# A change to a kernel

A Trainium2 kernel in raw Bass. Each change is traced through the code before it is run; then its result is given, and at the end why.

## The inputs

From the reference program:

~~~python
D_MODEL = 1024
BATCH = 1
SEQ = 256
DEPTH = 2
CTX_LEN = 256
GRID_W = 64
EPS = 1e-6
ADA_CHUNKS = 9
D_FF = 2816
FFN_RESIDUAL_WEIGHT = 0.5
D_MIX = D_MODEL
MLA_HEADS = 8
NOPE_DIM = 64
ROPE_DIM = 32
AXIS_DIM = ROPE_DIM // 2
QK_HEAD_DIM = NOPE_DIM + ROPE_DIM
V_HEAD_DIM = 64
Q_LORA = 384
KV_LORA = 256
ATT_WIDTH = MLA_HEADS * V_HEAD_DIM
ROPE_BASE = 10000.0
Q_BLOCK = 128
SG_GROUPS = 4
SG_GROUP_DIM = 64
SG_WIDTH = SG_GROUPS * SG_GROUP_DIM
CHUNK = 128
CONV_WIDTH = 256
CONV_K = 3
OFF_KV = Q_LORA
OFF_KPE = OFF_KV + KV_LORA
OFF_SG = OFF_KPE + ROPE_DIM
OFF_CONV = OFF_SG + 2 * SG_WIDTH
MIX_IN_DIM = OFF_CONV + 3 * CONV_WIDTH
HEAD_DIM = 64
D_MIX_2 = D_MODEL
D_MLSTM = D_MIX_2 // 2
D_NA = D_MIX_2 - D_MLSTM
H_MLSTM = D_MLSTM // HEAD_DIM
H_NA = D_NA // HEAD_DIM
N_GATE = 4 * H_MLSTM
D_IN = 4 * D_MLSTM + 3 * D_NA + N_GATE
MLSTM_CHUNK = 64
NA_ROWS_MAX = 8
NA_COLS = 16
D_FF_2 = 4 * D_MODEL
N_MOD = 6
F_BIAS_LO = 3.0
F_BIAS_HI = 6.0
_drawn_inputs = setup_inputs
def setup_inputs(seed=0):
    out = dict(first_inputs(seed))
    for name, value in second_inputs(seed + 1).items():
        if name != "x":
            out[name + "_2"] = value
    return out
def setup_inputs(seed=0):
    import zlib
    import numpy as np
    out = dict(_drawn_inputs(seed))
    spreads = {}
    factors = {'g_ffn1': 8.0,
     'g_mix': 5.236,
     'g_q_lat': 8.0,
     'g_kv_lat': 6.754,
     'g_q_head': 8.0,
     'g_k_head': 8.0,
     'g_sgu': 55.233,
     'b_spatial': 50.897,
     'g_out': 5.562,
     'g_ffn2': 8.0,
     'norm1_g_2': 6.916,
     'mlstm_norm_g_2': 64.0,
     'rpb_2': 50.088,
     'norm2_g_2': 4.84,
     'final_g_2': 8.116}
    for name, (base, spread) in spreads.items():
        noise = np.random.default_rng([zlib.crc32(name.encode()), seed]).standard_normal(out[name].shape)
        drawn = base * np.exp(spread * noise) if base else spread * noise
        out[name] = jnp.asarray(drawn.astype(out[name].dtype))
    for name, factor in factors.items():
        out[name] = (out[name] * factor).astype(out[name].dtype)
    return out
~~~

## The kernel

This version passes the check below. Parts that the changes do not touch are left out, as marked.

~~~python
from collections import namedtuple
from contextlib import ExitStack
import numpy as np
import concourse.bass as bass
from concourse import mybir
P = 128
D = 1024
DC = D // P
LAT, CTX = 256, 256
TOK = LAT + CTX
HALVES = ((0, LAT, 0), (LAT, TOK, 1))
EPS = 1e-6
GRID_W = 64
D_FF = 2816
PAIRS = D_FF // P
Q_LORA, KV_LORA, ROPE = 384, 256, 32
NOPE, QK, VD = 64, 96, 64
HEADS = 8
SG = 256
CONV = 256
QC, KC = Q_LORA // P, KV_LORA // P
# ... lines 22 to 24 left out
MC = D_MLP // P
HD = 64
HP = 4
CREDIT = 1
RING = 8
UNIT = 1024
# ... lines 31 to 33 left out
ATTN_BANK = 1
# ... lines 35 to 40 left out
ADA_BANKS = (5, 6)
FED_BANK = 7
FED_UP, FED_DOWN, FED_RING = 5, 2, 4
U_SWIGLU, U_DOWN = 2 * PAIRS, PAIRS
MIX_FM = QC + KC + 1 + 6 + 2
U_MIX = MIX_FM + 2
# ... lines 47 to 52 stand in the diff
SPAN = (slice(0, TOK), slice(0, TOK), slice(LAT, TOK), slice(LAT, TOK))
# ... lines 54 to 60 left out
    at, off = {}, 0
    def put(key, width):
        nonlocal off
        at[key] = (off, width)
# ... lines 65 to 79 left out
for _name, _w in (("ident", P), ("ones", P), ("rot1", P), ("cos1", LAT), ("sin1", LAT),
                  ("rot2", P), ("cos2", LAT), ("sin2", LAT), ("ada_sel", 8),
                  ("fed_sel", 8)):
    CONSTS[_name] = (_off, _w)
# ... lines 84 to 90 stand in the diff
                             "shifted", "which", "n", "src", "glu_end", "ada"), defaults=(None,) * 12 + (0,))
class NormSpec:
    pass
def make_plan():
# ... lines 95 to 99 left out
    def phase(kind, **more):
        adds = more.pop("adds")
        ph = Phase(kind=kind, at=Counts(**count), **more)
        for key, n in adds.items():
            count[key] += n
        plan.append(ph)
        return ph
    def norm(what, chunks, tokens, pieces, shifted, layer):
        n = chunks * pieces
        wide = ({"norm2": "mlp"}.get(what, what), layer) in SEVEN
        ada = plan[-1].ada if plan[-1].kind == "down7" else 0
        return phase("norm", what=what, chunks=chunks, tokens=tokens, pieces=pieces, shifted=shifted, layer=layer,
                     ada=ada, adds=dict(ada=ada, fed=ada, sq=chunks, sum=1, std=1, rstd=1, scaled=4 if wide else n, nout=n if shifted else 0))
    def swiglu(layer, which, tokens, ada):
        halves = tokens // LAT
        norm(which, DC, tokens, halves, True, layer)
        if (which, layer) in SEVEN:
# ... lines 117 to 127 left out
    for l in range(2):
        tokens = TOK if l == 0 else LAT
        halves = tokens // LAT
        tiles = tokens // P
        swiglu(l, "ffn1", TOK, 0 if l else FED_UP)
        norm("mix", DC, TOK, 2, True, l)
        phase("mix_in", layer=l, tokens=tokens, tiles=tiles,
              adds=dict(unit=U_MIX + 1, acc=MIX_FM + tiles, evac=MIX_FM + tiles))
        norm("q_lat", QC, tokens, 1, False, l)
        norm("kv_lat", KC, TOK, 1, False, l)
        phase("values", layer=l, tokens=tokens, adds=dict(values=4))
        phase("gating", layer=l, tokens=tokens, tiles=tiles, adds=dict(sg=1))
        norm("sg", 2, tokens, 1, False, l)
# ... lines 141 to 150 stand in the diff
        halves, tiles = tokens // LAT, tokens // P
        norm("norm1", DC, TOK, 2, True, l)
        phase("gates", layer=l, adds=dict(unit=1 + 2 * 4, gates=1))
        phase("pairs", layer=l, tokens=tokens, tiles=tiles, adds=dict(pair=HP, pairtile=2 * HP * tiles))
        phase("mix2", layer=l, which="mix2", tokens=tokens, n=U_OUT, adds=dict(unit=U_OUT, out=4, h=DC * halves))
        norm("norm2", DC, tokens, halves, True, l)
        if ("mlp", l) in SEVEN:
            phase("up7", layer=l, which="mlp", tokens=tokens, n=MC // 2,
                  adds=dict(unit=MC, glu=MC // 2, prep=MC // 2, comb=4, fold=MC // 2))
# ... lines 160 to 167 left out
PLAN, TOTAL = make_plan()
FED = [ph.at.ada - 1 + b for ph in PLAN if ph.kind in ("up7", "norm") for b in range(ph.ada)]
def build(nc, stream, fed_w, head_w, pair_m, pair_n, na_bias, sg_w, masks, consts, params, xT, ctxT, ctx2T, outT):
    units = TOTAL["unit"]
    with ExitStack() as ctx:
        def sb(name, shape):
            return ctx.enter_context(nc.sbuf_tensor(name, shape, F32))
        def sem(name):
            return ctx.enter_context(nc.semaphore(name))
        h = sb("h", [P, DC, TOK])
        xn = sb("xn", [P, DC, TOK])
        ring = sb("ring", [P, RING, UNIT])
# ... lines 180 to 186 left out
        eps = sb("eps", [P, 1])
        root_table = sb("root_table", [1, 1])
        sa = sb("sa", [P, 2, TOK])
        std = sb("std", [P, P])
        rstd = sb("rstd", [P, 3, P])
# ... lines 192 to 194 left out
        mix = sb("mix", [P, 6720])
        mix_at = [0]
        def carve(*shape):
            n = int(np.prod(shape))
            part = mix[:, mix_at[0]:mix_at[0] + n]
            mix_at[0] += n
            if len(shape) == 1:
                return part
            names = "abcd"[:len(shape)]
            return part.rearrange(f"p ({' '.join(names)}) -> p {' '.join(names)}",
                                  **{k: v for k, v in zip(names[1:], shape[1:])})
# ... lines 206 to 210 left out
        probs = sb("probs", [P, 2, TOK])
        probsT = sb("probsT", [P, 2, TOK])
        nmax = sb("nmax", [P, 4])
        rsum = sb("rsum", [P, 4])
        rinv = sb("rinv", [P, 4])
# ... lines 216 to 222 stand in the diff
        mix_at[0] = 0
        tri = carve(2, P)
        nabias = carve(2, 2, LAT)
# ... lines 226 to 232 left out
        PS = ctx.enter_context(nc.psum_tensor("PS", [P, 8, 512], F32))
        qlat, kvlat = arena[:, 0:3, :], arena[:, 3:5, :]
        cv = arena[:, 5:11, :]
        sgu = arena[:, 11:13, :]
        merged = arena[:, 13:21, :]
# ... lines 238 to 240 left out
        hval = arena[:, 25:29, :]
        hqk = arena[:, 29:31, :]
# ... lines 243 to 249 stand in the diff
        g_a = arena[0:64, 8, :]
# ... lines 251 to 268 left out
        ident, ones = const("ident"), const("ones")
        weights_in = [sem(f"weights_in{s}") for s in range(RING)]
        weights_used = sem("weights_used")
        params_in = sem("params_in")
        x_in = sem("x_in")
# ... lines 274 to 281 left out
        ada_done = sem("ada_done")
# ... lines 283 to 287 left out
        glu_done = sem("glu_done")
        out_ready = sem("out_ready")
        h_ready = sem("h_ready")
        norm_sq = sem("norm_sq")
        norm_sum = sem("norm_sum")
        norm_std = sem("norm_std")
        norm_rstd = sem("norm_rstd")
        norm_spread = sem("norm_spread")
        norm_scaled = sem("norm_scaled")
# ... lines 297 to 315 left out
        head_rotated = sem("head_rotated")
# ... lines 317 to 319 left out
        head_rope = sem("head_rope")
        score_ready = sem("score_ready")
        max_ready = sem("max_ready")
        exp_done = sem("exp_done")
        probs_turned = sem("probs_turned")
# ... lines 325 to 332 stand in the diff
        seven_comb = sem("seven_comb")
# ... lines 334 to 413 left out
        def beside(ph):
            i = PLAN.index(ph)
            return PLAN[i + 1:i + 8]
# ... lines 417 to 426 stand in the diff
        def unit_at(ph, j):
# ... lines 428 to 459 left out
        def out_bank(m):
            return (m + 4) % 8
# ... lines 462 to 467 left out
        def h_wait(eng, ph, c):
            if ph.at.h == 0:
                eng.wait_ge(x_in, 32)
            else:
                last = last_down(ph)
                eng.wait_ge(h_ready, last.at.h + (c + 1) * (last.tokens // LAT))
# ... lines 474 to 484 stand in the diff
            with sp.Fori(1, whole) as i:
                for s in range(RING):
                    sp.wait_ge(weights_used, i * RING + (s - RING + 2))
                    sp.dma_start(ring[:, s, :], stream[bass.ds(i * RING + s, 1)].rearrange("o p n -> p (o n)"))\
                        .then_inc(weights_in[s], 16)
            for u in range(whole * RING, units):
                sp.wait_ge(weights_used, u - RING + 2)
# ... lines 492 to 554 left out
        def _(pe):
            def unit_in(u0, j, i=0, rounds=1):
                u = u0 + j
                pe.wait_ge(weights_in[u % RING], i * (16 * rounds) + 16 * (u // RING + 1))
                return u % RING
# ... lines 560 to 591 left out
            def ada_turn(ph, block, i=0):
                banks = ADA_BANKS
                pe.wait_ge(ada_done, i + (ph.at.ada + block))
                pe.wait_ge(ada_row, i + (ph.at.ada + block + 1))
                for c in range(4):
                    m = pe.matmul(PS[:, banks[1], 8 * c:8 * c + 8], adarow[:, c * P:(c + 1) * P], const("ada_sel"),
# ... lines 598 to 611 stand in the diff
                if ph.ada:
                    pe.wait_ge(h_ready, ph.at.h)
                    fed_sum(ph, 0, 5, ph.at.ada)
                for n, q in enumerate(in_a_row(ph)):
                    pe.wait_ge(norm_rstd, q.at.rstd + 1)
# ... lines 617 to 630 stand in the diff
            def spread(src, bank, tokens):
                rows = tokens // 4
# ... lines 633 to 764 left out
            def mix2(ph):
# ... lines 766 to 769 left out
                for k in LATE_ROWS:
                    for m_ in range(DC):
                        m = mix2_row(ph, k, m_)
                        if k == 3:
                            if m_ in (0, 2, 4):
                                m.then_inc(weights_used, 1)
                        elif m_ % 2:
                            m.then_inc(out_ready, 1)
# ... lines 778 to 797 stand in the diff
                        m = pe.matmul(PS[:, out_bank(m_), 0:ph.tokens], ring[:, s, m_ * P:(m_ + 1) * P], rhs,
                                      start=isinstance(i, int) and k == 0, stop=True, skip_group_check=True)
                        if m_ == 0:
                            m.then_inc(weights_used, 1)
                        if m_ % 2:
                            m.then_inc(out_ready, 1)
# ... lines 804 to 871 left out
            def project(ph, p, j):
                if j == 0:
                    pe.wait_ge(headw_in, p * 16 + 16 * (ph.at.head + 1))
                src, n, o, cols = ((qlat, QC, 0, ph.tokens), (kvlat, KC, QC, TOK))[j]
                for k in range(n):
                    m = pe.matmul(PS[:, j, 0:cols], headw[:, (o + k) * P:(o + k + 1) * P], src[:, k, 0:cols],
                                  start=k == 0, stop=k == n - 1)
                m.then_inc(head_qk, 1)
# ... lines 880 to 897 left out
            def heads_before(ph):
                tiles, H0, T0 = ph.tiles, ph.at.head, ph.at.headtile
                def rotate(j, sem_):
                    pe.matmul(PS[:, 7 - j, 0:LAT], const("rot1"), qkraw[:, j, 0:LAT], start=True, stop=True)\
# ... lines 902 to 909 stand in the diff
                        for t in range(4 if j else tiles):
                            m = pe.matmul(PS[32 * t:32 * t + 32, j, 0:P], ones[:, 0:32],
                                          qkt[:, j, t * P:(t + 1) * P], start=True, stop=True)
                        m.then_inc(head_ss, 1)
                def spread_roots(p):
                    pe.wait_ge(head_rstd, p * 2 + (2 * H0 + 2))
                    for j in range(2):
                        m = spread(hrstd[:, j, :], j, TOK if j else ph.tokens)
                    m.then_inc(head_spread, 1)
                return rotate, sums, spread_roots
            def heads(ph):
                tiles, H0, T0 = ph.tiles, ph.at.head, ph.at.headtile
                rotate, sums, spread_roots = heads_before(ph)
                def scores(i, t):
                    keys = 0 if t < 2 else LAT
                    if t >= 2:
                        pe.wait_ge(exp_done, i * tiles + (T0 + t - 1))
# ... lines 927 to 993 stand in the diff
                    xn_in(ph, k)
                    m = pe.matmul(PS[:, 0, :], ring[:, s, k * P:(k + 1) * P], xn[:, k, :],
                                  start=k == 0, stop=k == DC - 1)
                    if k == 0:
                        m.then_inc(weights_used, 1)
                m.then_inc(gate_mm, 1)
                pe.wait_ge(ada_done, ph.at.ada)
# ... lines 1001 to 1055 left out
                def scores(i, t):
                    cols = SPAN[t]
                    for e in range(2):
                        r = slice(64 * e, 64 * e + 64)
                        keys = keys5[r, P:P + TOK] if t == 0 else keys5[r, cols]
                        pe.matmul(PS[:, pm_bank(2 * t + e), cols], qkraw[r, 0, t * P:(t + 1) * P], keys,
                                  start=True, stop=True).then_inc(pm_score, 1)
# ... lines 1063 to 1069 left out
                def turned(i, n, made, copied, turned_):
                    pe.wait_ge(made, i * per + (N0 + n + 1))
                    if n >= 1:
                        pe.wait_ge(copied, i * per + (N0 + n))
                    for k in range(4 - len(KEYS[n // 2]), 4):
                        m = pe.transpose(PS[:, 0, k * P:(k + 1) * P], probs[:, n % 2, k * P:(k + 1) * P], ident)
                    m.then_inc(turned_, 1)
# ... lines 1077 to 1125 left out
                    def beside(spot):
                        if not last:
                            mlstm_products(ph, i + 1, 3 * DC * spot // spots, 3 * DC * (spot + 1) // spots)
                            return
                        for k, m_ in rows[len(rows) * spot // spots:len(rows) * (spot + 1) // spots]:
                            m = mix2_row(after, k, m_)
                            if (k, m_) == rows[0]:
                                m.then_inc(weights_used, 1)
# ... lines 1134 to 1157 left out
            def mlp(ph):
                def eight(i, first):
                    for j in range(RING):
                        pe.wait_ge(relu_read, i * RING + (ph.at.silu + j - 3))
                        fm_unit(unit_in(ph.at.unit, j, i), j % 4, ph.tokens, ph if first and j == 0 else None)
                eight(0, True)
                with pe.Fori(1, MC // RING) as i:
                    eight(i, False)
            pe.wait_ge(setup_done, 1)
# ... lines 1167 to 1173 stand in the diff
        @block.scalar
        def _(act):
            chain = [0]
            def link(ins):
                chain[0] += 1
                ins.then_inc(act_chain, 1)
# ... lines 1180 to 1187 stand in the diff
                           ACT.Silu).then_inc(cond_ready, 1)
            def ada_copy(ph, block, i=0, bank=ADA_BANKS[0], row=0):
                act.wait_ge(ada_mm, i + (ph.at.ada + block))
                act.activation(adarow2[:, row, :], PS[:, bank, :], ACT.Copy).then_inc(ada_row, 1)
            def norm_copy(ph, c):
# ... lines 1193 to 1198 stand in the diff
                act.activation(squares(ph)[:, c, 0:ph.tokens], norm_spec(ph).src[:, c, 0:ph.tokens], ACT.Square)\
                    .then_inc(norm_sq, 1)
            def std_of(ph):
                s = norm_spec(ph)
                act.wait_ge(norm_sum, ph.at.sum + 1)
                if ph.at.rstd:
                    act.wait_ge(norm_rstd, ph.at.rstd)
# ... lines 1206 to 1212 stand in the diff
                link(act.activation(root_table[:, :], eps[0:1, :], ACT.Sqrt))
                if s.src is h and s.bank == 2 and last_down(ph).which == "mlp":
                    act.wait_ge(h_ready, ph.at.h)
                for c in range(ph.chunks):
                    if s.src is h:
# ... lines 1218 to 1223 stand in the diff
                            if cnd == 0:
                                norm_copy(ph, c)
                            act.wait_ge(norm_scaled, ph.at.scaled + 2 * cnd + c // 4 + 1)
# ... lines 1227 to 1352 left out
            def heads(ph):
                tiles, T0 = ph.tiles, ph.at.headtile
                raw, roots = heads_before(ph)
                def exps(i, t):
                    k = 0 if t < 2 else LAT
                    act.wait_ge(max_ready, i * tiles + (T0 + t + 1))
                    act.activation(probs[:, t % 2, k:TOK], PS[:, 2 + t % 2, k:TOK], ACT.Exp,
                                   bias=nmax[:, t:t + 1], accum_out=rsum[:, t:t + 1]).then_inc(exp_done, 1)
                def turned(i, t):
                    k = 0 if t < 2 else LAT
                    act.wait_ge(probs_turned, i * tiles + (T0 + t + 1))
# ... lines 1364 to 1369 stand in the diff
                        raw(i + 1)
                    turned(i, 0)
                    if not last:
                        roots(i + 1)
                    if tiles > 2:
# ... lines 1375 to 1395 stand in the diff
                o, _ = COLS[("b_gate", ph.layer)]
# ... lines 1397 to 1403 left out
            def pairs(ph):
# ... lines 1405 to 1516 left out
                weigh(0, 1)
# ... lines 1518 to 1525 stand in the diff
        @block.vector
        def _(dve):
            chain = [0, None, 0]
            def link(ins):
                chain[0] += 1
                ins.then_inc(dve_chain, 1)
                if chain[1] is None:
                    dve.wait_ge(dve_chain, chain[0])
                else:
                    dve.wait_ge(dve_chain, chain[1] * chain[2] + chain[0])
            def loop(i, per):
                chain[1], chain[2] = i, per
                return chain[0]
            def loop_end(start, times):
                assert chain[0] - start == chain[2], (chain[0] - start, chain[2])
                chain[0] = start + chain[2] * times
                chain[1] = None
# ... lines 1543 to 1555 left out
            def ada_add(ph, block, i=0, bank=ADA_BANKS[1]):
                ob, _ = COLS["b_ada"]
                first = ph.at.ada - 1 + block
                out = mod[:, bass.ds(i * 32 + 32 * first, 32)]
                bias = par[:, bass.ds(i * DC + (ob + DC * first), DC)]
                dve.wait_ge(ada_turned, i + (first + 1))
                tt(out.rearrange("p (h c j) -> p h c j", h=2, c=4),
                   PS[:, bank, 0:32].rearrange("p (c h j) -> p h c j", c=4, h=2),
# ... lines 1564 to 1569 stand in the diff
                s = norm_spec(ph)
                if ph.shifted:
                    dve.wait_ge(ada_done, s.blocks + 1)
                    if ph.at.scaled:
                        dve.wait_ge(norm_scaled, ph.at.scaled)
                    if ph.at.nout:
# ... lines 1576 to 1581 stand in the diff
                while PLAN[PLAN.index(ph) - 1 - place].kind == "norm":
                    place += 1
                dve.reciprocal(rstd[0:rows, place, :], std[0:rows, :]).then_inc(norm_rstd, 1)
                if before_seven(ph):
                    dve.wait_ge(norm_spread, ph.at.rstd + 1)
# ... lines 1587 to 1875 left out
            def heads_before(ph):
# ... lines 1877 to 1890 left out
                def normed(p):
# ... lines 1892 to 1894 left out
                    else:
                        tt(hqk[:, 0, 0:LAT], qkraw[:, 0, 0:LAT], PS[:, 0, 0:LAT], ALU.mult)
                        ins = tt(hqk[:, 1, :], qkraw[:, 1, :], PS[:, 1, :], ALU.mult)
                    ins.then_inc(head_rope, 1)
                return rope, roots, normed
            def heads(ph):
                tiles, T0 = ph.tiles, ph.at.headtile
                rope, roots, normed = heads_before(ph)
                def maxes(i, t):
                    k = 0 if t < 2 else LAT
# ... lines 1905 to 1938 stand in the diff
                dve.wait_ge(gate_mm, G + 1)
# ... lines 1940 to 2051 left out
            def mlp(ph):
                with dve.Fori(0, MC // RING) as i:
                    for j in range(RING):
                        dve.wait_ge(relu_read, i * RING + (ph.at.silu + j + 1))
# ... lines 2056 to 2068 stand in the diff
    return w.reshape(DC, P, m, P).transpose(2, 1, 0, 3).reshape(m, P, UNIT)
def unit_tm(w):
    n = w.shape[1]
    return w.reshape(DC * n // UNIT, UNIT // n, P, n).transpose(0, 2, 1, 3).reshape(-1, P, UNIT)
def unit_rows(w):
    return w.reshape(-1, P, UNIT)
def unit_seven(w):
    pairs = w.shape[0] // (2 * P)
# ... lines 2077 to 2090 left out
    axis = ROPE // 2
# ... lines 2092 to 2136 left out
def layout(x, c, ctx, c_ctx, w_ada, b_ada, g_ffn1, w_ffn1_in, w_ffn1_out, g_mix, w_mix_in, g_q_lat, w_q_up, g_kv_lat,
# ... lines 2138 to 2141 left out
    ada = np.concatenate([unit_ada(w_ada[0]), unit_ada(w_ada[1]), unit_ada(w_ada_2[0]), unit_ada(w_ada_2[1])])
# ... lines 2143 to 2152 left out
        pair_m.append(np.concatenate([fm[j] for j in (q_, k_, o_)], axis=2))
        pair_n.append(np.concatenate([fm[j] for j in (nq, nk)], axis=2))
        gate_units += [unit_tm(np.ascontiguousarray(w[v_])), unit_tm(np.ascontiguousarray(w[nv]))]
        na_bias.append(neighbour_bias(rpb_2[l]))
    parts = []
    for ph in PLAN:
# ... lines 2159 to 2164 left out
        if ph.kind == "up7":
            w = unit_fm(w_mlp1_2[l - 2] if ph.which == "mlp" else
                        interleaved((w_ffn1_in if ph.which == "ffn1" else w_ffn2_in)[l]))
            parts.append(w)
# ... lines 2169 to 2176 stand in the diff
            parts += [unit_fm(q), unit_fm(kv), unit_fm(padded(kpe, NOPE, P)),
# ... lines 2178 to 2197 left out
        np.repeat(b_spatial[l], 64, axis=0).reshape(2, P, P).transpose(1, 0, 2).reshape(P, 2 * P)], axis=1)
# ... lines 2199 to 2217 left out
    return dict(pair_m=np.concatenate(pair_m), pair_n=np.concatenate(pair_n), na_bias=np.concatenate(na_bias),
                masks=scan_masks(), stream=stream, fed_w=ada[FED].reshape(-1, P, UNIT), head_w=head_w.reshape(2 * HEADS, P, HW), sg_w=sg_w, consts=consts,
                params=params,
                xT=np.ascontiguousarray(x[0].T), ctxT=np.ascontiguousarray(ctx[0].T),
                ctx2T=np.ascontiguousarray(ctx_2[0].T))
# ... lines 2223 to 2232 left out
~~~

## The check

Each version is built for the chip and then run in the instruction-level simulator with its race detector on. The run must end, and the outputs must be finite and agree with the reference within bounds. A version can fail by a data race, a semaphore race, a deadlock, NaN or inf, wrong values, a read of memory that it has not written, or a refusal by the build. The simulator fills memory that was never written with NaN and refuses most reads of bytes that still belong to an earlier tile. The race detector takes semaphore waits and drains, with what follows from them, as order. Queue order serves between TensorE's matmuls and transposes, except in the row-tile case below; on another engine it does not order a compute instruction's write after an earlier compute instruction's read, whatever the distance. It also counts as data races, when nothing orders them, two engines on one PSUM bank and 32-partition quadrant, reads included; two matmuls from different row tiles of one tiling mode into one bank and quadrant; and two Pool instructions in which different Q7 cores both read or both write the same 16 partitions, the cores being counted from each operand's start partition. A wait on an engine's compute instruction covers its earlier compute instructions. Most reads of SBUF or PSUM bytes last written under another tensor's name are refused, padding included.

## Change 1, to the kernel above

~~~diff
--- before.py
+++ after.py
@@ -47,6 +47,8 @@
 FM_BEFORE, FM_BESIDE = QC + KC + 1, 8
 CV_ORDER = ((1, 0), (2, 0), (0, 0), (1, 1), (2, 1), (0, 1))
 U_OUT = DC
+MIX_FIRST = DC // 2
+FREE_TILES, THEN_TILES, ENDED_TILES, NORM_TILE = (4, 1, 2), (6, 7), (0, 3), 5
 EARLY_ROWS, LATE_ROWS = (0, 1, 2, 4, 5, 6), (3, 7)
 EARLY_TILES, NEXT_TILES, LAST_TILES = (6, 7), (2, 3, 4), (0, 5, 1)
 KEYS = ((1, 2, 3, 0), (0, 1, 2, 3), (2, 3), (2, 3))
@@ -84,7 +86,7 @@
     _off += _w
 N_CONSTS = _off
 COUNTED = ("unit", "acc", "evac", "silu", "glu", "out", "h", "sq", "sum", "std", "rstd", "scaled", "nout", "ada",
-           "sg", "head", "headtile", "merge", "gates", "pair", "pairtile", "values",
+           "sg", "head", "headtile", "gates", "pair", "pairtile", "values",
            "fed", "prep", "comb", "fold", "folding", "step")
 Counts = namedtuple("Counts", COUNTED)
 Phase = namedtuple("Phase", ("kind", "at", "layer", "what", "tokens", "tiles", "blocks", "chunks", "pieces",
@@ -141,10 +143,8 @@
         norm("cv", 2, tokens, 1, False, l)
         phase("heads", layer=l, tokens=tokens, tiles=tiles, ada=HEADS - 1,
               adds=dict(unit=(HEADS - 1) * DC, ada=HEADS - 1, head=HEADS, headtile=HEADS * tiles))
-        phase("turn", layer=l, tokens=tokens, tiles=tiles, adds=dict(merge=4))
         norm("attn", 4, tokens, 1, False, l)
-        phase("down", layer=l, which="mix", tokens=tokens, n=U_OUT, src="merged", glu_end=0,
-              adds=dict(unit=U_OUT, out=4 * U_OUT, h=DC * halves))
+        phase("mix1", layer=l, which="mix", tokens=tokens, n=U_OUT, adds=dict(unit=U_OUT, out=4, h=DC * halves))
         swiglu(l, "ffn2", tokens, 0 if l else FED_UP)
     for l in range(2, 4):
         tokens = TOK if l == 2 else LAT
@@ -216,7 +216,7 @@
         gqs = sb("gqs", [P, 1])
         small = sb("small", [P, 64])
         headw = carve(HW)
-        attn_tok = carve(4, HEADS * VD)
+        fed_store = carve(4, HEADS * VD)
         vpad = carve(4, 4, P)
         sgw = carve(6 * P)
         zc = carve(2, 2, LAT + 2)
@@ -243,7 +243,7 @@
         hroots = arena[:, 31, :].rearrange("p (r j n) -> p r j n", r=2, j=2)
         hstd, hrstd = hroots[:, 0], hroots[:, 1]
         hidden = arena
-        fed_sums = ([attn_tok[:, 2 * j:2 * j + 2, :].rearrange("p a n -> p (a n)") for j in range(2)],
+        fed_sums = ([fed_store[:, 2 * j:2 * j + 2, :].rearrange("p a n -> p (a n)") for j in range(2)],
                     [fed_more[:, :], arena[:, 22:24, :].rearrange("p a n -> p (a n)")])
         fed_ring = [arena[:, 24 + 2 * r:26 + 2 * r, :].rearrange("p a n -> p (a n)") for r in range(FED_RING)]
         merged2 = arena[:, 0:8, :]
@@ -325,8 +325,7 @@
         probsT_ready = sem("probsT_ready")
         pv_ready = sem("pv_ready")
         attn_done = sem("attn_done")
-        attn_turned = sem("attn_turned")
-        merge_ready = sem("merge_ready")
+        probs_scaled = sem("probs_scaled")
         out_done = sem("out_done")
         relu_read = silu_done
         seven_prep = sem("seven_prep")
@@ -417,10 +416,10 @@
         def made_beside(ph):
             return ph.kind in ("values", "gating") or ph.kind == "norm" and ph.what in ("q_lat", "kv_lat", "sg", "cv")
         def squares(ph):
-            at = {"q_lat": 25, "kv_lat": 28, "sg": 21, "cv": 23}.get(ph.what, 24)
+            at = {"q_lat": 25, "kv_lat": 28, "sg": 21, "cv": 23, "attn": 5}.get(ph.what, 24)
             return arena[:, at:at + ph.chunks, :]
         def norm_bank(ph):
-            before = [q for q in PLAN[:PLAN.index(ph)] if q.kind in ("down", "down7", "mix2")]
+            before = [q for q in PLAN[:PLAN.index(ph)] if q.kind in ("down", "down7", "mix1", "mix2")]
             return 2 if before and before[-1].kind == "down7" else out_bank(0)
         def before_seven(ph):
             return PLAN.index(ph) + 1 < len(PLAN) and PLAN[PLAN.index(ph) + 1].kind == "up7"
@@ -474,11 +473,13 @@
                 if ph.layer == 2:
                     eng.wait_ge(ctx2_in, 16)
         def last_down(ph):
-            return [q for q in PLAN[:PLAN.index(ph)] if q.kind in ("down", "down7", "mix2")][-1]
+            return [q for q in PLAN[:PLAN.index(ph)] if q.kind in ("down", "down7", "mix1", "mix2")][-1]
         gate_sums = nc.dram_tensor("gate_sums", (64, TOK), F32, kind="Internal").ap()
         block = ctx.enter_context(nc.Block())
         @block.sync
         def _(sp):
+            for at, src in ((0, xT), (LAT, ctxT)):
+                sp.dma_start(h[:, :, at:at + LAT], src.rearrange("(c p) t -> p c t", p=P)).then_inc(x_in, 16)
             for u in range(RING):
                 sp.dma_start(ring[:, u, :], stream[u]).then_inc(weights_in[u], 16)
             whole = units // RING
@@ -598,14 +599,20 @@
                                   start=True, stop=True)
                 m.then_inc(ada_turned, 1)
             def ada(ph):
+                first = PLAN[1]
+                norm_sums(first)
+                norm_roots(first, 0)
                 with pe.Fori(0, ph.blocks) as i:
                     for k in range(0, DC, 2):
                         ada_units(ph, 0, k, k, i)
                     ada_turn(ph, 0, i)
             def norm(ph):
                 s = norm_spec(ph)
-                if ph.at.std:
-                    pe.wait_ge(norm_std, ph.at.std)
+                if ph == PLAN[1]:
+                    return
+                if ph.what == "attn":
+                    return attn_norm(ph)
+                pe.wait_ge(norm_std, ph.at.std)
                 if s.bank == 2 and s.src is h:
                     pe.wait_ge(seven_folded, last_down(ph).at.fold + 3)
                 norm_sums(ph)
@@ -617,14 +624,15 @@
                     spread(rstd[:, n, :], norm_spec(q).bank, q.tokens).then_inc(norm_spread, 1)
                 if ph.ada:
                     fed_sum(ph, 1, 7, ph.at.ada)
-            def norm_sums(ph):
+            def norm_sums(ph, chunks=None):
                 s = norm_spec(ph)
-                for c in range(ph.chunks):
+                for c in chunks or range(ph.chunks):
                     pe.wait_ge(norm_sq, ph.at.sq + c + 1)
                     for t in range(ph.tokens // P):
                         m = pe.matmul(PS[32 * t:32 * t + 32, s.bank, 0:P], ones[:, 0:32],
                                       squares(ph)[:, c, t * P:(t + 1) * P], start=c == 0, stop=c == ph.chunks - 1)
-                m.then_inc(norm_sum, 1)
+                if c == ph.chunks - 1:
+                    m.then_inc(norm_sum, 1)
             def norm_roots(ph, place):
                 pe.wait_ge(norm_rstd, ph.at.rstd + 1)
                 spread(rstd[:, place, :], norm_spec(ph).bank, ph.tokens).then_inc(norm_spread, 1)
@@ -778,20 +786,15 @@
                         else:
                             m.then_inc(weights_used, 1)
             def down(ph):
-                src = hidden if ph.src == "hidden" else merged if ph.layer < 2 else merged2
+                src = hidden
                 head = ph.n % RING or RING
                 def rows(i, k):
                     s = unit_in(ph.at.unit, k, i)
-                    if ph.src == "hidden":
-                        pe.wait_ge(glu_done, i * RING + (ph.glu_end - ph.n + k + 1))
-                    if ph.src == "merged" and ph.layer < 2:
-                        pe.wait_ge(norm_scaled, ph.at.scaled - 4 + min(k, 3) + 1)
+                    pe.wait_ge(glu_done, i * RING + (ph.glu_end - ph.n + k + 1))
                     for m_ in range(DC):
-                        if ph.src == "merged" and ph.layer < 2 and k == 0 and out_bank(m_) == ATTN_BANK:
-                            pe.wait_ge(norm_scaled, ph.at.scaled)
-                        if ph.src == "hidden" and isinstance(i, int) and k == 0 and m_ == 1:
+                        if isinstance(i, int) and k == 0 and m_ == 1:
                             pe.wait_ge(ada_done, ph.at.ada)
-                        if ph.src == "hidden" and isinstance(i, int) and k == 0 and m_ == 4:
+                        if isinstance(i, int) and k == 0 and m_ == 4:
                             pe.wait_ge(glu_done, ph.glu_end)
                         rhs = src[:, k, 0:ph.tokens] if isinstance(i, int) else \
                             src[:, bass.ds(i * RING + k, 1), 0:ph.tokens].rearrange("p o n -> p (o n)")
@@ -902,8 +905,8 @@
                         .then_inc(sem_, 1)
                 def sums(p):
                     pe.wait_ge(head_raw, p * 2 + (2 * H0 + 1))
-                    if not isinstance(p, int):
-                        pe.wait_ge(attn_done, p * tiles + (T0 - tiles + CREDIT))
+                    if p:
+                        pe.wait_ge(attn_done, p - 1 + (H0 + CREDIT))
                     rotate(0, head_rot)
                     for j in range(2):
                         pe.wait_ge(head_sq, p * 2 + (2 * H0 + j + 1))
@@ -927,67 +930,128 @@
                     pe.matmul(PS[:, 2 + t % 2, keys:TOK], hqk[:, 0, t * P:(t + 1) * P], hqk[:, 1, keys:TOK],
                               start=True, stop=True).then_inc(score_ready, 1)
                 def turned(i, t):
-                    pe.wait_ge(exp_done, i * tiles + (T0 + t + 1))
+                    pe.wait_ge(probs_scaled, i * tiles + (T0 + t + 1))
+                    if t:
+                        pe.wait_ge(probsT_ready, i * tiles + (T0 + t))
                     for k in range(0 if t < 2 else 2, 4):
                         m = pe.transpose(PS[:, 4, k * P:(k + 1) * P], probs[:, t % 2, k * P:(k + 1) * P],
                                          ident)
                     m.then_inc(probs_turned, 1)
-                def values(i, t, last):
-                    k0 = 0 if t < 2 else 2
-                    pe.wait_ge(probsT_ready, i * tiles + (T0 + t + 1))
-                    pe.wait_ge(attn_done, i * tiles + (T0 + t + CREDIT))
-                    if t == 0 and not last:
-                        pe.wait_ge(head_rotated, i + (H0 + 2))
+                def values(i, pair, last):
+                    k0 = 2 * pair
+                    pe.wait_ge(probsT_ready, i * tiles + (T0 + 2 * pair + 2))
+                    if pair == 0:
+                        pe.wait_ge(attn_done, i + (H0 + CREDIT))
+                        if not last:
+                            pe.wait_ge(head_rotated, i + (H0 + 2))
                     for k in range(k0, 4):
-                        m = pe.matmul(PS[:, 7, 0:VD], probsT[:, t % 2, k * P:(k + 1) * P],
-                                      hval[:, k, bass.ds(i * VD, VD)], start=k == k0, stop=k == 3)
+                        for e in range(2):
+                            m = pe.matmul(PS[64 * e:64 * e + 64, 7, pair * P:(pair + 1) * P],
+                                          hval[:, k, i * VD:(i + 1) * VD], probsT[:, e, k * P:(k + 1) * P],
+                                          start=k == k0, stop=k == 3)
                     m.then_inc(pv_ready, 1)
-                def iteration(i, last):
-                    fill = (lambda k: None) if last else (lambda k: ada_units(ph, 0, k, k, i))
+                def iteration(i):
+                    fill = lambda k: ada_units(ph, 0, k, k, i)
                     pe.wait_ge(head_rope, i + (H0 + 1))
                     scores(i, 0)
                     scores(i, 1)
-                    if not last:
-                        project(ph, i + 1, 0)
-                        project(ph, i + 1, 1)
+                    project(ph, i + 1, 0)
+                    project(ph, i + 1, 1)
                     if tiles == 2:
                         fill(0)
                     turned(i, 0)
-                    if not last:
-                        sums(i + 1)
+                    sums(i + 1)
                     fill(0 if tiles > 2 else 2)
-                    values(i, 0, last)
                     if tiles > 2:
                         scores(i, 2)
                         turned(i, 1)
                         scores(i, 3)
                         fill(2)
-                        values(i, 1, last)
+                        values(i, 0, False)
                         fill(4)
                         turned(i, 2)
+                        fill(6)
+                        turned(i, 3)
+                        spread_roots(i + 1)
                     else:
+                        turned(i, 1)
                         fill(4)
-                        turned(i, 1)
-                    fill(6)
-                    if not last:
+                        values(i, 0, False)
+                        fill(6)
                         spread_roots(i + 1)
+                    ada_turn(ph, 0, i)
                     if tiles > 2:
-                        values(i, 2, last)
+                        values(i, 1, False)
+                def last_iteration(i):
+                    attn, out = (PLAN[PLAN.index(ph) + e] for e in (1, 2))
+                    rows = [(k, m_) for m_ in FREE_TILES for k in range(MIX_FIRST, DC)]
+                    spots = 2 * tiles
+                    def beside(spot):
+                        for k, m_ in rows[len(rows) * spot // spots:len(rows) * (spot + 1) // spots]:
+                            m = mix1_row(out, k, m_)
+                            if (k, m_) == rows[0]:
+                                m.then_inc(weights_used, 1)
+                    pe.wait_ge(head_rope, i + (H0 + 1))
+                    scores(i, 0)
+                    scores(i, 1)
+                    pe.wait_ge(norm_scaled, attn.at.scaled)
+                    pe.wait_ge(ada_done, out.at.ada)
+                    norm_sums(attn, range(3))
+                    beside(0)
+                    beside(1)
+                    turned(i, 0)
+                    beside(2)
+                    if tiles > 2:
+                        scores(i, 2)
+                    turned(i, 1)
+                    if tiles > 2:
+                        scores(i, 3)
+                    beside(3)
+                    values(i, 0, True)
+                    if tiles > 2:
+                        beside(4)
+                        turned(i, 2)
+                        beside(5)
+                        beside(6)
                         turned(i, 3)
-                        if not last:
-                            ada_turn(ph, 0, i)
-                    values(i, tiles - 1, last)
-                    if tiles == 2 and not last:
-                        ada_turn(ph, 0, i)
-                with pe.Fori(0, HEADS - 1) as i:
-                    iteration(i, False)
-                iteration(HEADS - 1, True)
-            def turn(ph):
-                pe.wait_ge(attn_done, ph.at.headtile + CREDIT)
-                for c in range(4):
-                    for t in range(ph.tiles):
-                        m = pe.transpose(PS[:, c, t * P:(t + 1) * P], attn_tok[:, t, c * P:(c + 1) * P], ident)
-                    m.then_inc(attn_turned, 1)
+                        beside(7)
+                        values(i, 1, True)
+                for i in range(HEADS - 1):
+                    iteration(i)
+                last_iteration(HEADS - 1)
+            def mix1_row(ph, k, m_):
+                return pe.matmul(PS[:, out_bank(m_), 0:ph.tokens],
+                                 ring[:, unit_in(ph.at.unit, (k - MIX_FIRST) % DC), m_ * P:(m_ + 1) * P],
+                                 merged[:, k, 0:ph.tokens], start=k == MIX_FIRST, stop=True, skip_group_check=True)
+            def attn_norm(ph):
+                out = PLAN[PLAN.index(ph) + 1]
+                first = range(MIX_FIRST, DC)
+                for m_ in THEN_TILES:
+                    for k in first:
+                        mix1_row(out, k, m_)
+                norm_sums(ph, (3,))
+                for m_ in ENDED_TILES:
+                    for k in first:
+                        mix1_row(out, k, m_)
+                norm_roots(ph, 0)
+            def mix1(ph):
+                tiles = [m_ for m_ in range(DC) if m_ != NORM_TILE]
+                for k in range(2):
+                    pe.wait_ge(norm_scaled, ph.at.scaled - 4 + k + 1)
+                    for m_ in tiles:
+                        mix1_row(ph, k, m_)
+                pe.wait_ge(norm_scaled, ph.at.scaled)
+                for k in (*range(MIX_FIRST, DC), 0, 1):
+                    m = mix1_row(ph, k, NORM_TILE)
+                    if k != MIX_FIRST:
+                        m.then_inc(weights_used, 1)
+                for k in range(2, 4):
+                    for m_ in range(DC):
+                        m = mix1_row(ph, k, m_)
+                        if m_ == 0:
+                            m.then_inc(weights_used, 1)
+                        if k == 3 and m_ % 2:
+                            m.then_inc(out_ready, 1)
             def gates(ph):
                 s = unit_in(ph.at.unit, 0)
                 for k in range(DC):
@@ -1167,7 +1231,7 @@
             pe.wait_ge(params_in, 32)
             pe.wait_ge(cond_ready, 1)
             run = dict(ada=ada, norm=norm, swiglu=swiglu, down=down, mix_in=mix_in, heads=heads,
-                       turn=turn, gates=gates, pairs=pairs, mlp=mlp, up7=up7, down7=down7, mix2=mix2)
+                       mix1=mix1, gates=gates, pairs=pairs, mlp=mlp, up7=up7, down7=down7, mix2=mix2)
             for ph in PLAN:
                 if not made_beside(ph):
                     run[ph.kind](ph)
@@ -1180,8 +1244,6 @@
                 act.wait_ge(act_chain, chain[0])
             act.dma_start(cst[:, :], consts).then_inc(params_in, 16)
             act.dma_start(par[:, :], params).then_inc(params_in, 16)
-            act.dma_start(h[:, :, 0:LAT], xT.rearrange("(c p) t -> p c t", p=P)).then_inc(x_in, 16)
-            act.dma_start(h[:, :, LAT:TOK], ctxT.rearrange("(c p) t -> p c t", p=P)).then_inc(x_in, 16)
             act.wait_ge(params_in, 32)
             act.wait_ge(setup_done, 1)
             act.activation(cond[:, :, 0:4], col("cond", None, 0, 4 * DC).rearrange("p (c j) -> p c j", j=4),
@@ -1193,6 +1255,7 @@
                 if ph.ada and c in (1, 3):
                     ada_copy(ph, c // 2, bank=(5, 7)[c // 2], row=c // 2)
             def ada(ph):
+                stats(PLAN[1])
                 with act.Fori(0, ph.blocks) as i:
                     ada_copy(ph, 0, i)
             def square(ph, c):
@@ -1206,7 +1269,7 @@
                 rows = ph.tokens // 4
                 act.activation(std[0:rows, :], PS[0:rows, s.bank, 0:P], ACT.Sqrt, bias=eps[0:rows, :],
                                scale=1.0 / s.dim).then_inc(norm_std, 1)
-            def norm(ph):
+            def stats(ph):
                 s = norm_spec(ph)
                 if ph.at.sum:
                     act.wait_ge(norm_sum, ph.at.sum)
@@ -1218,6 +1281,15 @@
                         h_wait(act, ph, c)
                     square(ph, c)
                 std_of(ph)
+            def norm(ph):
+                s = norm_spec(ph)
+                if ph.what == "attn":
+                    act.wait_ge(attn_done, ph.at.head + CREDIT)
+                    square(ph, 3)
+                    std_of(ph)
+                    return
+                if ph != PLAN[1]:
+                    stats(ph)
                 if before_seven(ph):
                     for a, b, cnd in s.pieces:
                         for c in range(ph.chunks):
@@ -1364,6 +1436,7 @@
                     act.activation(probsT[:, t % 2, k:TOK], PS[:, 4, k:TOK], ACT.Copy)\
                         .then_inc(probsT_ready, 1)
                 def iteration(i, last):
+                    attn = PLAN[PLAN.index(ph) + 1]
                     exps(i, 0)
                     exps(i, 1)
                     if not last:
@@ -1375,21 +1448,20 @@
                         exps(i, 2)
                         turned(i, 1)
                         exps(i, 3)
+                        act.wait_ge(pv_ready, i * (tiles // 2) + (T0 // 2 + 1))
                         turned(i, 2)
                         if not last:
                             ada_copy(ph, 0, i)
+                    if last:
+                        link(act.activation(root_table[:, :], eps[0:1, :], ACT.Sqrt))
                     turned(i, tiles - 1)
                     if tiles == 2 and not last:
                         ada_copy(ph, 0, i)
-                with act.Fori(0, HEADS - 1) as i:
-                    iteration(i, False)
-                iteration(HEADS - 1, True)
-            def turn(ph):
-                for c in range(4):
-                    act.wait_ge(attn_turned, ph.at.merge + c + 1)
-                    act.activation(merged[:, c, 0:ph.tokens], PS[:, c, 0:ph.tokens], ACT.Copy)\
-                        .then_inc(merge_ready, 1)
-                act.wait_ge(merge_ready, ph.at.merge + 4)
+                    if i % 2 == 0 and i:
+                        act.wait_ge(attn_done, ph.at.head + i + CREDIT)
+                        square(attn, i // 2 - 1)
+                for i in range(HEADS):
+                    iteration(i, i == HEADS - 1)
             def gates(ph):
                 G = ph.at.gates
                 act.wait_ge(gate_mm, G + 1)
@@ -1518,8 +1590,8 @@
                 with act.Fori(0, HP - 1) as i:
                     iteration(i, False)
                 iteration(HP - 1, True)
-            run = dict(ada=ada, norm=norm, swiglu=swiglu, down=lambda ph: None, mix2=lambda ph: None, mix_in=mix_in, up7=up7, down7=down7,
-                       heads=heads, turn=turn, gates=gates, pairs=pairs, mlp=mlp)
+            run = dict(ada=ada, norm=norm, swiglu=swiglu, down=lambda ph: None, mix1=lambda ph: None, mix2=lambda ph: None, mix_in=mix_in, up7=up7, down7=down7,
+                       heads=heads, gates=gates, pairs=pairs, mlp=mlp)
             for ph in PLAN:
                 if not made_beside(ph):
                     run[ph.kind](ph)
@@ -1564,6 +1636,14 @@
                    bias.rearrange("p (h c j) -> p h c j", h=2, j=1).broadcast_to([P, 2, 4, 4]),
                    ALU.add).then_inc(ada_done, 1)
             def ada(ph):
+                first = PLAN[1]
+                s = norm_spec(first)
+                dve.wait_ge(norm_std, 1)
+                dve.reciprocal(rstd[:, 0, :], std[:, :]).then_inc(norm_rstd, 1)
+                dve.wait_ge(norm_spread, 1)
+                for c in range(0, first.chunks, 4):
+                    link(tt(s.dst[:, c:c + 4, :], s.src[:, c:c + 4, :],
+                            PS[:, s.bank:s.bank + 1, :].broadcast_to([P, 4, TOK]), ALU.mult))
                 with dve.Fori(0, ph.blocks) as i:
                     ada_add(ph, 0, i)
             def norm(ph):
@@ -1576,6 +1656,11 @@
                         dve.wait_ge(norm_out, ph.at.nout)
                     link(stt(gain.rearrange("p (c j) -> p c j", j=2), s.scale, 1.0,
                              s.g.rearrange("p (c o) -> p c o", o=1).broadcast_to([P, DC, 2]), ALU.add, ALU.mult))
+                if ph == PLAN[1]:
+                    dve.sem_inc(norm_scaled, 4)
+                    up7_prep(PLAN[2], 0)
+                    up7_prep(PLAN[2], 1)
+                    return
                 dve.wait_ge(norm_std, ph.at.std + 1)
                 rows = ph.tokens // 4
                 place = 0
@@ -1905,34 +1990,45 @@
                     dve.wait_ge(score_ready, i * tiles + (T0 + t + 1))
                     dve.tensor_reduce(nmax[:, t:t + 1], PS[:, 2 + t % 2, k:TOK], AXX, ALU.max, negate=True)\
                         .then_inc(max_ready, 1)
-                def outs(i, t):
+                def normalized(i, t):
+                    k = 0 if t < 2 else LAT
                     dve.wait_ge(exp_done, i * tiles + (T0 + t + 1))
                     link(dve.reciprocal(rinv[:, t:t + 1], rsum[:, t:t + 1]))
-                    dve.wait_ge(pv_ready, i * tiles + (T0 + t + 1))
-                    dve.tensor_scalar(attn_tok[:, t, bass.ds(i * VD, VD)], PS[:, 7, 0:VD],
-                                      rinv[:, t:t + 1], None, ALU.mult).then_inc(attn_done, 1)
+                    dve.tensor_scalar(probs[:, t % 2, k:TOK], probs[:, t % 2, k:TOK], rinv[:, t:t + 1], None,
+                                      ALU.mult).then_inc(probs_scaled, 1)
+                def outs(i):
+                    dve.wait_ge(pv_ready, (i + 1) * (tiles // 2) + T0 // 2)
+                    out = merged[64 * (i % 2):64 * (i % 2) + 64, i // 2, 0:ph.tokens]
+                    for e in range(2):
+                        ins = dve.tensor_scalar(
+                            out.rearrange("p (a b n) -> p a b n", b=2, n=P)[:, :, e, :],
+                            PS[64 * e:64 * e + 64, 7, 0:tiles // 2 * P].rearrange("p (a n) -> p a n", n=P),
+                            1.0, None, ALU.mult)
+                    ins.then_inc(attn_done, 1)
                 def iteration(i, last):
                     maxes(i, 0)
                     maxes(i, 1)
+                    normalized(i, 0)
+                    normalized(i, 1)
                     if not last:
                         roots(i + 1)
-                    outs(i, 0)
                     if tiles > 2:
                         maxes(i, 2)
                         maxes(i, 3)
-                        outs(i, 1)
+                        normalized(i, 2)
+                        normalized(i, 3)
+                    if tiles == 2:
+                        outs(i)
                     if not last:
                         normed(i + 1)
+                    if tiles > 2 and not last:
+                        ada_add(ph, 0, i)
                     if tiles > 2:
-                        outs(i, 2)
-                    outs(i, tiles - 1)
-                    if not last:
+                        outs(i)
+                    if tiles == 2 and not last:
                         ada_add(ph, 0, i)
-                with dve.Fori(0, HEADS - 1) as i:
-                    start = loop(i, 2 + tiles)
-                    iteration(i, False)
-                    loop_end(start, HEADS - 1)
-                iteration(HEADS - 1, True)
+                for i in range(HEADS):
+                    iteration(i, i == HEADS - 1)
             def gates(ph):
                 G = ph.at.gates
                 o, _ = COLS[("b_gate", ph.layer)]
@@ -2056,13 +2152,11 @@
                         r = sa[:, j % 2, 0:ph.tokens]
                         tt(hidden[:, bass.ds(i * RING + j, 1), 0:ph.tokens].rearrange("p o n -> p (o n)"), r, r,
                            ALU.mult).then_inc(glu_done, 1)
-            run = dict(ada=ada, norm=norm, swiglu=swiglu, down=down, mix2=down, up7=up7, down7=down7, mix_in=mix_in,
-                       heads=heads, turn=lambda ph: None, gates=gates, pairs=pairs, mlp=mlp)
+            run = dict(ada=ada, norm=norm, swiglu=swiglu, down=down, mix1=down, mix2=down, up7=up7, down7=down7, mix_in=mix_in,
+                       heads=heads, gates=gates, pairs=pairs, mlp=mlp)
             for ph in PLAN:
                 if made_beside(ph):
                     continue
-                if ph.kind == "norm" and ph.what == "attn":
-                    dve.wait_ge(merge_ready, ph.at.merge)
                 run[ph.kind](ph)
 def unit_fm(w):
     m = w.shape[1] // P
@@ -2169,8 +2263,10 @@
         if ph.kind == "down7":
             parts.append(unit_seven(w_mlp2_2[l - 2] if ph.which == "mlp" else
                                     (w_ffn1_out if ph.which == "ffn1" else w_ffn2_out)[l]))
+        if ph.kind == "mix1":
+            parts.append(np.roll(unit_rows(w_mix_out[ph.layer]), -MIX_FIRST, axis=0))
         if ph.kind in ("down", "mix2"):
-            parts.append(unit_rows({"ffn1": w_ffn1_out, "mix": w_mix_out, "ffn2": w_ffn2_out}[ph.which][l] if l < 2
+            parts.append(unit_rows({"ffn1": w_ffn1_out, "ffn2": w_ffn2_out}[ph.which][l] if l < 2
                                    else {"mix2": w_out_2, "mlp": w_mlp2_2}[ph.which][l - 2]))
         if ph.kind == "mix_in":
             q, kv, kpe, sgm, cvm = np.split(w_mix_in[l], cut, axis=1)
~~~

### Trace

1. Hunks in order.
- Constants: MIX_FIRST=4 and the tile orders. The `merge` count goes.
- Plan: `turn` is removed, and `down` for mix becomes `mix1` with out=4.
- `attn_tok` is renamed `fed_store`. `attn_turned` and `merge_ready` go, `probs_scaled` comes.
- Attention squares move to arena 5..8.
- The x/ctx loads move from the ACT queue to SP.
- The first norm (PLAN[1]) runs inside `ada` on PE, ACT and DVE.
- PE: `sums` waits `attn_done` per head. Attention values come out feature-major in bank 7. `last_iteration`, `mix1_row`, `attn_norm` and `mix1` are new, and loops are unrolled.
- ACT: `stats` is split from `norm`, and squares run inside heads.
- DVE: `normalized` scales probs, and `outs` writes `merged`.
- Host: mix weights are rolled by -4.

2. Hoisted norm. Are its inputs ready? ACT `stats(PLAN[1])` goes through `h_wait`, `x_in` >= 32, and SP gives 16+16. PE follows `norm_sq`, then DVE follows `norm_std` 1 and `norm_spread` 1. DVE reads h only behind that chain. With no earlier down phase the bank is out_bank(0)=4, and ada uses 5 and 6. All three engines put the norm before their ada loop, so no cycle forms.

3. `dve.sem_inc(norm_scaled, 4)` is a sequencer operation, and the Trainium skill's PSUM page warns that such an increment does not signal completion of engine work. Can it announce unfinished xn or gain? Both xn products and the gain go through `link`, which waits on `dve_chain`. They have completed before the increment. The count 4 equals `scaled=4 if wide`.

4. Values arithmetic. lhsT is hval[key, 64], rhs is probsT[key, 128 tokens], so the output is 64 features by 128 tokens at partitions 64e. Tile t=2*pair+e lands at columns pair*128. `outs` maps (a,b,n) to token 256a+128b+n, which agrees. Head i goes to chunk i//2, partition 64*(i%2), i.e. feature 64i. The DVE moves between partition halves 0 and 64; each operand starts on a quadrant, and its input and output starts are separate in the skill's held model. Each instruction has one PSUM input.

5. Do `start` flags in bank 7 harm an open sum? For one pair, e=0 writes quadrants 0-1 and e=1 writes quadrants 2-3, so the zero regions are apart. Pair 1's start clears bits over pair 0's columns, but pair 0 is finished and only bits are cleared. Its data stays.

6. Semaphore counts. pv_ready rises tiles//2 per head. Layer 0: 16 in all. Layer 1 has T0=32, T0//2=16, and `outs(0)` waits 1+16. `outs(7)` in layer 0 waits 16. Per-head attn_done: `values(i,0)` waits i+H0+1, meaning heads 0..i-1 plus the credit. `attn.at.head + CREDIT` is all eight. These agree.

7. Bank 7 between rotation and values. `sums(i+1)` has p-1=i and waits i+H0+1, so `outs(i-1)` has read. `values(i,0)` then waits `head_rotated` i+H0+2, so the rotated result has been consumed. Both directions are covered for i=0, 3 and 6.

8. probs and probsT reuse with four tiles. exps(i,2) overwrites probs slot 0 after ACT `turned(i,0)` saw probs_turned, which follows probs_scaled. turned(i,2) overwrites probsT slot 0 after waiting pv_ready 2i+T0//2+1, the value of `values(i,0)`. turned(i+1,0) waits on a PE transpose issued after `values(i,1)`. Bank 4: t>=1 waits the previous copy. t=0 follows the previous head's last values, which waited for all its copies. rinv[:, t] is rewritten only after exp of the next head, itself behind probs_scaled of this one.

9. Could the four-tile iteration deadlock? PE: turned 0, sums, scores 2, turned 1, scores 3, values 0, turned 2, fill 6, turned 3, spread, ada_turn, values 1. ACT: turned 0, roots, exps 2, turned 1, exps 3, pv wait, turned 2, ada_copy, turned 3. ada_copy needs fill 6, which precedes PE turned 3. DVE: maxes, normalized, roots, maxes 2/3, normalized 2/3, normed, ada_add, outs. Each wait is met by an earlier item. With two tiles, outs waits values 0, which precedes spread; normed and ada_add follow.

10. Bank 6 takes `ada_turn` in each head but the last; `sums` rotates only j=0, into bank 7. With four tiles ada_add(i) precedes outs(i), which values(i+1,0) waits for ahead of ada_turn(i+1). With two tiles ada_add(i) comes after outs(i). Does that leave a race? turned(i+1,0) precedes ada_turn(i+1) on PE and waits probs_scaled from DVE normalized(i+1,0), issued after ada_add(i). Covered, since that wait covers earlier DVE work.

11. Early mix rows. Tiles 4,1,2 are banks 0,5,6. Bank 0 is free by head_rope; 5 and 6 by ada_done >= out.at.ada. Bank 1 takes the attention sums. Tiles 6,7 are banks 2,3, used after the last values, whose probsT_ready wait follows all exps. Tiles 0,3 are banks 4,7, used after norm_sq of chunk 3, which ACT issues after its last copy and after all attn_done. Tile 5 is bank 1 and waits all scaled chunks. Rows 4..7 of merged are ready by norm_scaled at attn.at.scaled.

12. Weights. The roll places row 4 first, and (k-4)%8 selects it. weights_used gets 1 in heads, 5 in the tile-5 loop (k=5,6,7,0,1), and 2 for k=2,3: 8 in all. The increment at k=5 comes after row 4's last use in tile 5; at k=2 row 1 is finished. With base+1, SP may load u-8+2 <= base+1, up to base+7, so all eight units arrive. out_ready gets 4, at k=3 when each tile has all eight rows. The DVE `down` body that consumes it is left out; it already serves mix2 with 4.

13. Squares. At i=2,4,6 ACT waits for i heads plus credit and squares chunk 0,1,2; chunk 3 is squared in norm. norm_sums(range(3)) emits no norm_sum and (3,) does. Arena 5..8 overlays cv; do its readers finish? cv scaling is DVE work before heads as far as printed, and attn_done orders ACT after it. DVE scales merged in place only after norm_std, later than all squares.

14. Layer 1 edge: cols 0:256, two quadrants of sums, a=1 in the rearranges. Replacing loop variables by integers leaves `unit_in` right: u grows by j only, and i*16 counts rounds of eight. Integer-sensitive branches in left-out head lines cannot be read.

15. No fault is found. The riskiest access is the early mix accumulation in banks 0, 5 and 6, closed by `pe.wait_ge(ada_done, out.at.ada)` with the head_rope wait. The remaining doubt is the left-out `down` on DVE and the left-out head helpers. The forecast is a pass.

Verdict before the run: it passes the check (chance of passing: 77 in 100).

### Result

The version passed the check. It also gave the right result on a Trainium2 chip.

## Why change 1 passed

A near version failed with a data race:

~~~text
PsumBankConflict: PSUM bank conflict (core 0): PE WRITE(PS) and the earlier Activation READ(PS) both use PSUM bank 4, partitions 0-31, and nothing orders them: the earlier instruction is Activation instruction #164 and engine PE is only synchronized with Activation instructions through #163.
Prior Instruction I-11328 : ACT Activation wait:S[probs_turned]>=1 out=[dt.float32@probsT_set:[[1024, 128], [1, 512]]] in=[dt.float32@PS_set+2048:[[4096, 128], [1, 512]], 0, 1, 0] func=ActivationFunctionType.Copy  update:S[probsT_ready]++1
[cut]
~~~

From that version to this one:

~~~diff
--- before.py
+++ after.py
@@ -932,4 +932,6 @@
                 def turned(i, t):
                     pe.wait_ge(probs_scaled, i * tiles + (T0 + t + 1))
+                    if t:
+                        pe.wait_ge(probsT_ready, i * tiles + (T0 + t))
                     for k in range(0 if t < 2 else 2, 4):
                         m = pe.transpose(PS[:, 4, k * P:(k + 1) * P], probs[:, t % 2, k * P:(k + 1) * P],
~~~

The easiest break is bank 4. `turned` transposes every tile into `PS[:, 4, ...]`, and ACT copies it out to `probsT`. Before this change `values(i, 0, last)` sat between `turned(i, 0)` and `turned(i, 1)`; its `probsT_ready` wait at T0+t+1 made PE wait for that copy. Values now run per pair, after both transposes, so that protection is gone. The added `if t: pe.wait_ge(probsT_ready, i * tiles + (T0 + t))` replaces it: with T0=0, i=0, t=1 it demands 1, the first copy's increment. For t=0, PE has passed the previous head's last `values`, which waited for T0+4 (four tiles) or T0+2 (two) on top of i*tiles.

The near version lacks just those two lines. Its message names the ACT copy from bank 4 into `probsT`, waiting `probs_turned` >= 1, as #164, with PE synchronized only through #163. The PE write is not named; it is likely the transpose of `turned(0, 1)`. `probs_scaled` orders PE behind the exponentials and the DVE scaling, not behind this copy. The deciding rule, one bank and quadrant shared by two engines needs an order, comes from the message and from the Trainium skill's PSUM page. The near version on a chip: not run.

The trace in hindsight. The forecast was right. Step 8 decided it: "t>=1 waits the previous copy" closes the bank 4 hazard, and its t=0 argument recounts correctly for both tile counts. Recounted: `pv_ready` 16 for layer 0 and 17 for the first wait of layer 1; `weights_used` 1+5+2=8; banks 0, 5, 6, then 2, 3, then 4, 7, with tile 5 in bank 1. Steps 12, 13 and 14 leaned partly on left-out lines: the DVE `down` body, cv's readers and the head helpers. The pass settles these doubts for the checker, and the correct chip result agrees without proving the absence of a race."}

To carry over. When a consumer that waited for a PSUM copy-out is moved behind a second write to the same bank, check that the second write still waits for that copy. A wait on the write's input data need not cover the bank's earlier reader.
